# A change to a kernel

A Trainium2 kernel in raw Bass. Each change is traced through the code before it is run; then its result is given, and at the end why.

## The inputs

From the reference program:

~~~python
D_MODEL = 1024
BATCH = 1
SEQ = 256
DEPTH = 2
N_A = DEPTH // 2
N_B = DEPTH - N_A
N_DENSE = (DEPTH + 1) // 2
N_MOE = DEPTH // 2
GLA_HEADS = 4
GLA_DK = D_MODEL // 2 // GLA_HEADS
GLA_DV = D_MODEL // GLA_HEADS
GLA_QK = GLA_HEADS * GLA_DK
GLA_V = GLA_HEADS * GLA_DV
GLA_GATE_RANK = 16
GLA_GATE_NORM = 16.0
GLA_CHUNK = 64
GLA_IN = 2 * GLA_QK + GLA_V + GLA_GATE_RANK + GLA_V
SB_HEADS = 8
SB_HEAD_DIM = D_MODEL // SB_HEADS
SB_BLOCK = 128
FFN_DIM = 2816
N_EXPERTS = 8
TOP_K = 2
EXPERT_DIM = 3584
RMS_EPS = 1e-6
HEAD_DIM = 64
A_HEADS = 16
A_WIDTH = A_HEADS * HEAD_DIM
DILATED_PAIRS = ((128, 1), (512, 4), (2048, 16))
B_HEADS = D_MODEL // (2 * HEAD_DIM)
B_QK_WIDTH = 2 * B_HEADS * HEAD_DIM
B_V_DIM = 2 * HEAD_DIM
B_WIDTH = B_HEADS * B_V_DIM
IN_WIDTHS = (A_WIDTH, A_WIDTH, A_WIDTH, A_WIDTH,
             B_QK_WIDTH, B_QK_WIDTH, B_WIDTH, B_WIDTH,
             D_MODEL, D_MODEL)
IN_TOTAL = sum(IN_WIDTHS)
ROPE_THETA = 500000.0
ROPE_DIM = HEAD_DIM // 4
def setup_inputs(seed=0):
    out = dict(first_inputs(seed))
    for name, value in second_inputs(seed + 1).items():
        if name != "x":
            out[name + "_2"] = value
    return out
def setup_inputs(seed=0):
    import zlib
    import numpy as np
    out = dict(_drawn_inputs(seed))
    spreads = {}
    factors = {'norm_w_2': 3.996, 'lambda_k1_2': 3.127, 'subln_w_2': 8.0}
    for name, (base, spread) in spreads.items():
        noise = np.random.default_rng([zlib.crc32(name.encode()), seed]).standard_normal(out[name].shape)
        drawn = base * np.exp(spread * noise) if base else spread * noise
        out[name] = jnp.asarray(drawn.astype(out[name].dtype))
    for name, factor in factors.items():
        out[name] = (out[name] * factor).astype(out[name].dtype)
    return out
~~~

## The kernel

This version passes the check below. Parts that the changes do not touch are left out, as marked.

~~~python
import math
from contextlib import ExitStack, nullcontext
import concourse.bass as bass
from concourse import mybir
F32 = mybir.dt.float32
F32R = mybir.dt.float32r
I32 = mybir.dt.int32
ALU = mybir.AluOpType
ACT = mybir.ActivationFunctionType
AX = mybir.AxisListType.X
P = 128
D = 1024
S = 256
TT = S // P
KC = D // P
EPS = 1e-6
SUB_EPS = 1e-5
GLA_H, GLA_DK, GLA_DV, GLA_C, GLA_RANK = 4, 128, 256, 64, 16
# ... lines 19 to 24 left out
N_PAIRS = N_EXPERTS // 2
FC = 256
FFN_STEPS = FFN_DIM // FC
# ... lines 28 to 36 stand in the diff
A_H, A_HD = 16, 64
B_H, B_HD = 8, 64
NEG = -1e30
# ... lines 40 to 51 left out
G_HEAD = G_BGATE + GLA_H
# ... lines 53 to 62 left out
def room(ctx, nc, name, shape, dt=F32):
    tensor = ctx.enter_context(nc.sbuf_tensor(name, shape, dt))
    rest = -(-(-math.prod(shape[1:]) // 8) * 32) % LINE
    if rest:
        ctx.enter_context(nc.sbuf_tensor(name + "_rest", [P, rest // 4], F32))
    return tensor
class Sem:
    def __init__(self, nc, ctx, name):
        self.sem = ctx.enter_context(nc.semaphore(name))
        self.base = 0
# ... lines 73 to 76 left out
class Sems:
    def __init__(self, K, names):
        self.of = {}
        for n in names:
            shared = names[n] if isinstance(names, dict) else n
            if shared not in K.sems:
                K.sems[shared] = Sem(K.nc, K.ctx, shared)
            self.of[n] = K.sems[shared]
# ... lines 85 to 91 left out
class Stream:
    def __init__(self, nc, ctx, prefix, high, low):
        self.nc, self.ctx, self.prefix, self.high, self.low = nc, ctx, prefix, high, low
        self.rounded = ctx.enter_context(nc.semaphore(prefix + "rounded"))
        self.split = ctx.enter_context(nc.semaphore(prefix + "split"))
        self.rounded_first = ctx.enter_context(nc.semaphore(prefix + "rounded_first"))
        self.split_first = ctx.enter_context(nc.semaphore(prefix + "split_first"))
        self.used = ctx.enter_context(nc.semaphore(prefix + "used"))
        self.landing = {}
        self.landed = {}
        self.last = {}
        self.tiles = []
        self.parts = {}
        self.issued = 0
        self.cursor = {"act": 0, "dve": 0}
        self.taken = 0
        self.slot = 0
        self.first_half = None
        self.unsplit = 0
    def splits(self, number):
        return number - self.unsplit
    def sem(self, slot):
        if slot not in self.landing:
            self.landing[slot] = self.ctx.enter_context(self.nc.semaphore(f"{self.prefix}landed_{slot}"))
# ... lines 116 to 124 left out
        self.last[name] = n
# ... lines 126 to 128 left out
    def ahead(self):
# ... lines 130 to 147 left out
    def round_tile(self, act, place, memory, landed, value, before, first_half=None):
# ... lines 149 to 183 left out
def build(nc, I, out, stop=None, cap=CAP):
    with ExitStack() as ctx:
        K = Core()
        K.nc, K.I, K.ctx, K.cap = nc, I, ctx, cap
        K.block = ctx.enter_context(nc.Block())
        def sb(name, shape, dt=F32):
            return room(ctx, nc, name, shape, dt)
        K.h = sb("h", [P, TT, D])
        K.xT = (sb("xT_high", [P, KC, S], F32R), sb("xT_low", [P, KC, S], F32R))
        K.xn = sb("xn", [P, TT, D])
        K.ring = sb("ring", [P, RING, SLOT])
        high, low = sb("w_high", [P, SPLIT, SLOT], F32R), sb("w_low", [P, SPLIT, SLOT], F32R)
        K.consts = sb("consts_sb", [P, N_CONST])
        K.stat, K.sums, K.sums2 = sb("stat", [P, 4, TT]), sb("sums", [P, 2, TT]), sb("sums_again", [P, 2, TT])
        K.rstd, K.rstd1 = sb("rstd", [P, TT]), sb("rstd_first", [P, TT])
        K.bank = [ctx.enter_context(nc.psum_tensor(f"bank{i}", [P, 512], F32)) for i in range(8)]
        K.W = Stream(nc, ctx, "w_", high, low)
        K.s_x00, K.s_x01, K.s_half, K.s_x1, K.s_ident, K.s_consts, K.s_out = (ctx.enter_context(nc.semaphore(n)) for n in ("x_loaded_00", "x_loaded_01", "first_half_landed", "x_loaded_1", "ident_loaded", "consts_loaded", "out_stored"))
        K.mm, K.evac_act, K.evac_dve = (Sem(nc, ctx, n) for n in ("matmul", "evac_act", "evac_dve"))
        K.norm = {n: Sem(nc, ctx, n) for n in ("sumsq", "var", "std", "rstd", "xT_psum", "xT_high", "xT_low", "rowed", "sumsq2", "chain_norm", "std2",
                                               "h_scaled", "scaled_first", "scaled")}
        K.norm["chain"] = K.norm["chain_norm"]
        K.wr = tuple(sb("route_w_" + n, [P, KC, N_EXPERTS], F32R) for n in ("high", "low"))
        K.s_wr_high, K.s_wr_low = (ctx.enter_context(nc.semaphore("route_w_" + n)) for n in ("rounded", "rest"))
        K.gains_twice = sb("gains_twice", [P, KC])
        K.s_twice = ctx.enter_context(nc.semaphore("gains_twice"))
        K.w_router = sb("w_router", [P, KC, N_EXPERTS])
        K.s_router = ctx.enter_context(nc.semaphore("moe_router_loaded"))
        K.s_rows = ctx.enter_context(nc.semaphore("rows_loaded"))
        K.s_rowed = ctx.enter_context(nc.semaphore("rows_times_norm"))
        K.row_of_norm, K.row_last = sb("row_of_norm", [P, D]), sb("row_last", [P, D])
        K.lam_in = sb("lam_in", [P, 2, 4, B_HD])
        K.sems = {}
# ... lines 217 to 221 left out
        K.hy = K.sems
        K.const = lambda name: K.consts[:, C_AT[name][0]:C_AT[name][0] + C_AT[name][1]]
        K.ident = K.const("ident")
        K.gains = K.const("gains")
        K.slots = [(i, K.ring[:, i, :]) for i in range(RING)]
        before_hybrid = ctx.enter_context(ExitStack())
        wide = room(before_hybrid, nc, "ring_wide", [P, RING_WIDE - RING, SLOT], F32)
        K.slots_wide = K.slots + [(RING + i, wide[:, i, :]) for i in range(RING_WIDE - RING)]
        K.put = nc.dram_tensor("expert_rows", (TT * S, D), F32).ap()
        K.s_put = ctx.enter_context(nc.semaphore("rows_put"))
# ... lines 232 to 313 left out
def plan_proj(K, name, n, slots, head=False, given=0):
    at = list(range(K.W.taken, K.W.taken + given))
# ... lines 316 to 324 left out
    I, wide = K.I, K.slots_wide
    K.t_gla = plan_proj(K, "gla_in_tiles", 6, wide, True)
    K.t_gla_out = plan_proj(K, "gla_out_tiles", 2, wide, True)
    K.t_ffn = {u: K.W.plan(wide, tile_parts(I["ffn_tiles"][i])) for i, u in enumerate(step_order(FFN_STEPS))}
    K.t_sb = [K.W.plan(wide, tile_parts(I["sb_in_tiles"][2 * SB_BLOCKS[j][0] + half])) for j, half in tile_order(6, True)]
    K.t_sb_out = plan_proj(K, "sb_out_tiles", 2, wide, True)
    K.t_moe = len(K.W.tiles)
# ... lines 332 to 337 left out
class Turn:
    def __init__(self, K, targets, banks, ready, second=None):
        self.K, self.targets, self.banks, self.ready, self.nt = K, targets, banks, ready, len(targets)
        self.second = second
        self.base = {}
        for name, n in (("sumsq", 4), ("var", 1), ("std", 1), ("rstd", 1), ("xT_psum", 4), ("xT_high", 8 * self.nt), ("xT_low", 8 * self.nt)):
            sem = K.norm[name]
            self.base[name] = sem.base
            sem.close(n)
# ... lines 347 to 359 left out
        K = self.K
# ... lines 361 to 369 left out
    def act(self, act, n, ts=range(TT)):
        K = self.K
        for j, (_, dst) in enumerate(self.targets):
            for t in ts:
# ... lines 374 to 377 left out
                for c in range(4):
                    ins = K.nc.scalar.activation(self.piece(dst[0], n, t, c), self.bank(n, t, c)[:, c * P:(c + 1) * P], ACT.Copy,
                                                 scale=self.gain(j, n, c))
# ... lines 381 to 383 left out
        K = self.K
# ... lines 385 to 396 left out
        K = self.K
# ... lines 398 to 409 left out
        self.K.nc.vector.scalar_tensor_tensor(out=self.K.stat[:, 0, :], in0=self.K.sums[:, 0, :], scalar=EPS * D, in1=self.K.sums[:, 1, :],
                                              op0=ALU.add, op1=ALU.add).then_inc(self.K.norm["var"].sem, 1)
# ... lines 412 to 417 left out
class LastNorm(Turn):
    def __init__(self, K, ready, row):
        self.row = row
        Turn.__init__(self, K, [], (), ready)
        for name, n in (("rowed", 3), ("scaled_first", 2), ("scaled", 2)):
            sem = K.norm[name]
            self.base[name] = sem.base
    def times_row(self, dve, n, ts=range(TT)):
        K = self.K
# ... lines 427 to 434 left out
        K = self.K
# ... lines 436 to 440 left out
        K = self.K
        self.wait(dve, "rowed", 2)
        K.nc.vector.tensor_scalar(K.h[:, 1, 0:512], K.h[:, 1, 0:512], K.rstd[:, 1:2], None, ALU.mult).then_inc(K.norm["scaled"].sem, 1)
        K.nc.vector.scalar_tensor_tensor(out=K.h[:, 1, 512:D], in0=K.h[:, 1, 512:D], scalar=K.rstd[:, 1:2], in1=self.row[:, 512:D],
                                         op0=ALU.mult, op1=ALU.mult).then_inc(K.norm["scaled"].sem, 1)
class TurnTwice(Turn):
    def __init__(self, K, targets, banks, ready, row, second):
        Turn.__init__(self, K, targets, banks, ready, second)
        self.row, self.two = row, {}
        for name, n in (("rowed", 4), ("sumsq2", 4), ("chain", 6), ("std2", 1), ("h_scaled", 4)):
            sem = K.norm[name]
            self.base[name] = sem.base
            sem.close(n)
    def times_row(self, dve, n):
        K = self.K
# ... lines 456 to 461 left out
        K = self.K
# ... lines 463 to 467 left out
        K, n = self.K, 0
# ... lines 469 to 484 left out
        K = self.K
# ... lines 486 to 502 left out
        K = self.K
# ... lines 504 to 508 left out
    first = [(0, 0), (1, 0), (0, 1), (1, 1)] if head else [(0, 0), (0, 1), (1, 0), (1, 1)]
    return first + [(j, half) for j in range(2, n) for half in range(2)]
def project(K, blocks, lhs, dst=None, head=None, tail=None, lhs_ready=(), target=lambda j: 0, between=None, begun=0):
    nc, W = K.nc, K.W
    n, first = len(blocks), W.taken
# ... lines 514 to 516 left out
    add = dst is None
# ... lines 518 to 602 left out
def block_half(nc, bank, lhs, W, place, t, half, pe, number, turned=None, closed=False):
# ... lines 604 to 609 left out
        last = matmul3(nc, bank[:], tuple(x[:, kk, t * P:(t + 1) * P] for x in lhs), W.operand(place, slice(k * 512, (k + 1) * 512)),
                       start=(kk == 0), stop=(kk == KC - 1 or closed and k == 3), skip_group_check=closed)
    return last
def transposes(nc, K, bank, srcs, width=P):
    for j, src in enumerate(srcs):
        last = nc.tensor.transpose(bank[:, j * width:(j + 1) * width], src, K.ident)
    return last
def gla(K, head):
    nc, W, B = K.nc, K.W, K.bank
    first, first_out = K.t_gla[0], K.t_gla_out[0]
# ... lines 620 to 622 left out
    with ExitStack() as ctx:
        def sb(name, shape):
            return room(ctx, nc, name, shape, F32)
        def sem(name):
            return K.ctx.enter_context(nc.semaphore(name))
# ... lines 628 to 1044 left out
def ffn(K, head):
    nc, W, B = K.nc, K.W, K.bank
    N, first = FFN_STEPS, W.taken
    W.taken += 3 * N
    number = K.t_ffn
# ... lines 1050 to 1204 left out
        def sb(name, shape):
            return room(ctx, nc, name, shape, F32)
# ... lines 1207 to 1553 left out
class ExpertSems:
    def __init__(self, nc, ctx, prefix, stream, first, value, scattered_before, put=0, splits=None, free=None, hh_at=None, unsplit=None, memory=None):
        (self.sel, self.gath, self.xh, self.xg, self.silu, self.hid, self.tp, self.hh, self.hT, self.ya, self.yv, self.gps,
         self.gst, self.sc, self.add, self.half) = (
            ctx.enter_context(nc.semaphore(prefix + n)) for n in
            ("chosen", "gathered", "x_rounded", "x", "silu", "hidden", "hiddenT_psum", "hiddenT_rounded", "hiddenT", "y_act",
             "y_dve", "gateT_psum", "gateT", "scattered", "added", "y_half"))
        self.stream, self.first = stream, first
        self.value = value
        self.scattered_before = scattered_before
        self.put = put
        self.splits, self.free, self.hh_at, self.unsplit, self.memory = splits, free, hh_at, unsplit, memory
# ... lines 1566 to 1575 stand in the diff
            self.seq = [(kind, sum(k == kind for k in kinds[:i])) for i, kind in enumerate(kinds)]
        else:
# ... lines 1578 to 1592 stand in the diff
    STEPS = 2 * N
    order = step_order(STEPS)
    PER = len(order)
    number = {u: i for i, u in enumerate(order)}
# ... lines 1597 to 1603 stand in the diff
    done, slot_of, previous = [0.0], [None] * len(transfers), [None] * len(transfers)
    for u in range(len(transfers)):
        done.append(done[-1] + (FEW_TILE if narrow_at(u) else WIDE_TILE))
    free_at = lambda u: done[u + 1] if narrow_at(u) else done[max(0, u - SPLIT + 1)] + WIDE_TILE
    last_in = {}
    for v, u in enumerate(transfers):
        if v <= MOE_RING:
            slot = (CYCLE + (ONCE,))[v]
        elif v < PAIRS * PER:
# ... lines 1613 to 1619 left out
    with ExitStack() as ctx:
        def sb(name, shape, dt=F32):
            return room(ctx, nc, "moe_" + name, shape, dt)
# ... lines 1623 to 1625 left out
        posm = sb("slot_of", [P, TT, E + 2])
        gate = sb("gate", [P, TT, E + 2])
        table = sb("table", [1, 2 * E + 1], I32)
        by_place = sb("by_place", [P, 5 * TT * E])
        ahead = sb("ahead", [P, TT, E, E])
        placed = {n: by_place[:, i * TT * E:(i + 1) * TT * E].rearrange("p (t e) -> p t e", t=TT) for i, n in enumerate(("slot_of", "gate", "slot_over"))}
        placed_rows = by_place[:, 3 * TT * E:].rearrange("p (t e c) -> p t e c", t=TT, e=E)
# ... lines 1633 to 1644 stand in the diff
        picked = weighted[:, :, 0:E * E].rearrange("p t (n e) -> p t n e", n=E)
        summed = sb("gate_summed", [P, S])
        rows = K.xn
        xg = K.xT
        sg = sb("silu", [P, 2, FC])
        hid = sb("hidden", [P, 2, FC])
        hT = (sb("hiddenT_high", [P, 2, 2 * P], F32R), sb("hiddenT_low", [P, 2, 2 * P], F32R))
        with ExitStack() as same_place:
            stage = room(same_place, nc, "moe_stage", [P, TT, D])
# ... lines 1654 to 1662 left out
        runs = [None] * len(transfers)
# ... lines 1664 to 1681 left out
        def narrow_tile(n, u):
            n, u = over_tile(n, u)
            return n < PAIRS and rounds[n].narrow(order[u][1])
        split_tiles, last_at, made_splits, made_free = 0, {}, {}, {}
        for n in range(PAIRS + 1):
            for u in range(PER if n < PAIRS else SPLIT):
                at = n * PER + u
                made_splits[n, u] = first + split_tiles + (0 if narrow_tile(n, u) else 1)
                made_free[n, u] = last_at.get(at % SPLIT, first + at - SPLIT + 1)
                if not narrow_tile(n, u):
# ... lines 1692 to 1698 stand in the diff
        first_sel = K.sems["roped"]
        few_gathered, few_ready = K.sems["q_out"], K.sems["k_out"]
        def make_few_sel(dve):
            dve.wait_ge(experts_placed.sem, experts_placed.at(1))
            for t in range(TT):
                ins = nc.vector.tensor_scalar(sel[:, t, P:].rearrange("p (h n) -> p h n", h=2), slot_numbers[:, 0:FEW].unsqueeze(1).broadcast_to([P, 2, FEW]),
# ... lines 1705 to 1712 left out
        def few_gathered_act(act):
            act.wait_ge(few_gathered.sem, few_gathered.at(1))
            nc.scalar.activation(x_few.rearrange("p k n -> p (k n)"), B[2][:], ACT.Copy).then_inc(few_ready.sem, 1)
        def make_sel(dve, G, pair, slot_numbers, slot_of, first=False, r=plain):
            for t in range(TT):
                for q in range(1 if first else 2):
                    to, numbers = sel[:, t, q * P:(q + 1) * P], slot_numbers
                    if q and r.few:
                        to = to.rearrange("p (h n) -> p h n", h=2)
                        numbers = slot_numbers[:, 0:FEW].unsqueeze(1).broadcast_to([P, 2, FEW])
                    ins = nc.vector.tensor_scalar(to, numbers, slot_of[:, t, bass.ds(r.place(pair, q), 1)], None, ALU.is_equal)
                if t == 0 and first:
                    ins.then_inc(first_sel.sem, 1)
            ins.then_inc(G.sel, 1)
        GATHERED = (2, 3, 7, 6)
        def gather(pe, G, n, turned, width=2 * P, before=plain):
            pe.wait_ge(G.sel, n + 1)
            pe.wait_ge(K.s_xn, TT)
            for g, b in enumerate(GATHERED):
                if g == 1 and before.few:
                    pe.wait_ge(G.ya, 2 * before.place(n - 1, 1) + 2)
# ... lines 1734 to 1742 left out
        def gathered_act(act, G, n, narrow=False):
            for g, b in enumerate(GATHERED):
                act.wait_ge(G.gath, 4 * n + g + 1)
                if not narrow:
                    nc.scalar.activation(pair_of(xg[0], g), B[b][:], ACT.Copy).then_inc(G.xh, 1)
# ... lines 1748 to 1753 left out
                nc.scalar.activation(x_few[:, 2 * g:2 * g + 2, :], bank[:, :, P:P + FEW], ACT.Copy).then_inc(G.xh, 1)
        def gathered_dve(dve, G, n, narrow=False):
            for g, b in enumerate(GATHERED):
                dve.wait_ge(G.xh, 4 * n + g + 1)
                if not narrow:
                    nc.vector.tensor_tensor(pair_of(xg[1], g), B[b][:], pair_of(xg[0], g).bitcast(F32), ALU.subtract).then_inc(G.xg, 1)
# ... lines 1760 to 1779 stand in the diff
        def rest_of_tile(dve, G, n, u):
            at = G.first + u
            G.stream.rest_of_tile(dve, at % SPLIT, G.memory(n, u), G.splits(n, u))
        def turn_bank(s):
            return B[4][:, 0:S] if s == STEPS - 1 else B[6][:, (s % 2) * S:(s % 2 + 1) * S]
        def pe_run(pe, G, n, pair, first_step, late, put=(False, False), beside={}, r=plain):
            F = G.stream
            def few_gate_up(s, half):
                u = number["guB" if half else "guA", s]
                if half == 0:
                    if r.seq[s][1] == 0:
                        pe.wait_ge(*((G.xh, 4 * n + 4) if n else (few_ready.sem, few_ready.at(1))))
                    if s >= 2:
                        pe.wait_ge(G.hid, n * STEPS + s - 1)
# ... lines 1794 to 1801 left out
            def few_down(s):
                u, c = number["dn", s], r.seq[s][1]
                pe.wait_ge(*G.value(u, n))
                pe.wait_ge(G.hT, n * STEPS + s + 1)
# ... lines 1806 to 1813 left out
            def gate_up(s, half):
# ... lines 1815 to 1820 left out
                elif half == 0 and s >= 2:
                    pe.wait_ge(G.hid, n * STEPS + s - 1)
# ... lines 1823 to 1829 left out
            def turn(s):
                pe.wait_ge(G.hid, n * STEPS + s + 1)
                transposes(nc, K, turn_bank(s), [hid[:, s % 2, f * P:(f + 1) * P] for f in range(1 if r.narrow(s) else 2)]).then_inc(G.tp, 1)
            def down(s, halves=(0, 1)):
# ... lines 1834 to 1836 left out
                pe.wait_ge(G.hT, n * STEPS + s + 1)
# ... lines 1838 to 1848 left out
            def turn_sel(q):
                if G.scattered_before(r.place(n, q)):
                    pe.wait_ge(G.add, 4 * G.multiplied(n * 2 + q))
                pe.wait_ge(G.hid, n * STEPS + r.at[q, r.turn_at])
                last = transposes(nc, K, B[7], [weighted[:, t, :] for t in range(TT)])
                last.then_inc(G.gps, 1)
            def row_and_gate(q):
                if pair == 0:
                    pe.wait_ge(experts_placed.sem, experts_placed.at(2))
                pe.wait_ge(G.hid, n * STEPS + r.at[q, r.put_at[q]])
# ... lines 1859 to 1862 left out
            for s in range(STEPS):
# ... lines 1864 to 1868 left out
                gate_up(s, 1)
                if s == 0:
                    first_step()
# ... lines 1872 to 1877 stand in the diff
                    down(s - 1, (1,))
                elif s == STEPS - 1:
                    late()
                    turn(s)
                    down(s - 1)
                elif s:
                    down(s - 1)
                q, c = r.seq[s]
                if put[q] and c == r.put_at[q]:
# ... lines 1887 to 1890 left out
        def act_run(act, G, n, last_tile, late, put=(False, False), beside={}, r=plain):
            def used(kind, s):
                return n * PER + (G.first + number[kind, s] + 1)
# ... lines 1894 to 1896 left out
            def turned(s):
                act.wait_ge(G.tp, n * STEPS + s + 1)
                if s >= 2:
                    act.wait_ge(G.stream.used, used("dn", s - 2))
                if r.narrow(s):
                    nc.scalar.activation(hT_few[:, s % 2, :], turn_bank(s)[:, 0:P], ACT.Copy).then_inc(G.hT, 1)
                    return
                nc.scalar.activation(hT[0][:, s % 2, :], turn_bank(s), ACT.Copy).then_inc(G.hh, 1)
            def finished(q):
                m = r.place(n, q)
                act.wait_ge(G.half, m + 1)
                if put[q]:
                    if m >= 2:
                        act.wait_ge(K.s_put, 16 * (m - 1))
                    to, gate_of = stage[:, m % 2, :], slot_gates[:, q:q + 1]
                    if r.few and q:
                        act.wait_ge(G.stream.used, used("dn", r.last[q]))
                        nc.scalar.activation(to[:, 0:512], B[3][:], ACT.Copy, scale=gate_of).then_inc(G.ya, 2)
                        return
                    nc.scalar.activation(to[:, 0:512], B[0][:], ACT.Copy, scale=gate_of).then_inc(G.ya, 1)
                    act.wait_ge(G.stream.used, used("dn", r.last[q]))
                    nc.scalar.activation(to[:, 512:], B[1][:], ACT.Copy, scale=gate_of).then_inc(G.ya, 1)
# ... lines 1919 to 1924 stand in the diff
                nc.scalar.activation(y[0][:, 0:512], B[0][:], ACT.Copy, scale=slot_gates[:, q:q + 1]).then_inc(G.ya, 1)
                act.wait_ge(G.stream.used, used("dn", r.last[q]))
                nc.scalar.activation(y[0][:, 512:], B[1][:], ACT.Copy, scale=slot_gates[:, q:q + 1]).then_inc(G.ya, 1)
            for s in range(STEPS):
                q, c = r.seq[s]
                for done in range(2):
                    if s == r.last[done] + 2:
                        finished(done)
# ... lines 1933 to 1936 left out
                if put[q] and c == r.put_at[q] + 1:
                    act.wait_ge(G.gst, r.place(n, q) + 1)
                    nc.scalar.activation(slot_gates[:, q:q + 1], B[7][:, 1:2], ACT.Copy)
                if not put[q] and c == r.turn_at + 1:
                    act.wait_ge(G.gst, r.place(n, q) + 1)
                    nc.scalar.activation(summed[:], B[7][:, 0:S], ACT.Copy, accum_out=slot_gates[:, q:q + 1])
                split(number["guA", s])
                act.wait_ge(G.stream.used, used("guB", s))
                if s >= 2:
                    act.wait_ge(G.hid, n * STEPS + s - 1)
                gates = FC // 2 if r.narrow(s) else FC
                nc.scalar.activation(sg[:, s % 2, 0:gates], B[4 + s % 2][:, 0:gates], ACT.Silu).then_inc(G.silu, 1)
# ... lines 1949 to 1958 left out
        def dve_run(dve, G, n, pair, last_tile, first_step, third_step, late, put=(False, False), rows_in={}, r=plain):
# ... lines 1960 to 1966 left out
                nc.vector.tensor_tensor(hT[1][:, s % 2, :], turn_bank(s), hT[0][:, s % 2, :].bitcast(F32), ALU.subtract).then_inc(G.hT, 1)
            def weigh(q):
                for t in range(TT):
                    nc.vector.tensor_scalar(weighted[:, t, :], sel[:, t, q * P:(q + 1) * P], placed["gate"][:, t, bass.ds(r.place(pair, q), 1)], None, ALU.mult)
            def finished(q):
                dve.wait_ge(G.silu, n * STEPS + r.at[q, r.turn_at + 1] + 1)
                for half in range(2):
                    cols = slice(512 * half, 512 * (half + 1))
                    dve.wait_ge(G.ya, 2 * r.place(n, q) + half + 1)
                    nc.vector.scalar_tensor_tensor(out=y[1][:, cols], in0=B[half][:], scalar=slot_gates[:, q:q + 1], in1=y[0][:, cols].bitcast(F32),
                                                   op0=ALU.mult, op1=ALU.subtract).then_inc(G.yv, 1)
# ... lines 1978 to 1983 stand in the diff
                if s == 0:
                    first_step()
# ... lines 1986 to 1992 stand in the diff
                dve.wait_ge(G.silu, n * STEPS + s + 1)
                if s >= 2:
                    dve.wait_ge(G.tp, n * STEPS + s - 1)
                gates = FC // 2 if r.narrow(s) else FC
                nc.vector.tensor_tensor(hid[:, s % 2, 0:gates], sg[:, s % 2, 0:gates], B[4 + s % 2][:, gates:2 * gates], ALU.mult).then_inc(G.hid, 1)
                if s == STEPS - 1 and late is None:
                    turned(s)
                split(number["guB", s])
                if s == STEPS - 1 and late is not None:
                    late()
                    turned(s)
                if s:
                    split(number["dn", s - 1])
                q, c = r.seq[s]
                if put[q] and c == r.put_at[q]:
                    m = r.place(n, q)
                    dve.wait_ge(G.gps, m + 1)
                    if r.narrow(s):
                        nc.vector.scalar_tensor_tensor(out=row_of[:, m:m + 1], in0=B[7][:, 0:1], scalar=2.0, in1=K.const("row_at")[:, 4:5],
                                                       op0=ALU.mult, op1=ALU.add).then_inc(G.gst, 1)
                    else:
# ... lines 2014 to 2023 stand in the diff
            def then(ins):
                ins.then_inc(K.sems["chain"].sem, 1)
                K.sems["chain"].close(1)
                dve.wait_ge(K.sems["chain"].sem, K.sems["chain"].base)
            flat = lambda x: x.rearrange("p t e -> p (t e)")
            nc.vector.tensor_copy(row_gate[:, :, :, 1], gate[:, :, 0:E])
            then(nc.vector.tensor_tensor_scan(flat(count[:, 0]), K.const("count_on"), flat(chosen[:]), 0.0, ALU.mult, ALU.add))
            then(nc.vector.tensor_tensor(count[:, 1], count[:, 0], chosen[:], ALU.subtract))
            then(nc.vector.scalar_tensor_tensor(out=count[:, 0], in0=count[:, 1], scalar=float(S), in1=posm[:, :, 0:E], op0=ALU.mult, op1=ALU.subtract))
# ... lines 2033 to 2036 left out
        def place_experts(pool):
# ... lines 2038 to 2047 left out
            by_places(placed["slot_of"], posm[:, :, 0:E])
            pool.sem_inc(experts_placed.sem, 1)
            count_overflows(then)
            pool.wait_ge(rows_numbered.sem, rows_numbered.at(1))
            by_places(placed["gate"], gate[:, :, 0:E])
            for c in range(2):
                by_places(placed_rows[:, :, :, c], row_gate[:, :, :, c])
            then(nc.gpsimd.tensor_copy(placed["slot_over"][:, :, 0:E], placed["slot_of"][:, :, 0:E]))
# ... lines 2056 to 2062 stand in the diff
            nc.vector.tensor_tensor(hv, stage[:, t, half * 512:(half + 1) * 512], hv, ALU.add).then_inc(summed_rows.sem, 1)
        def add_block(dve, k, t):
            for half in range(2):
                add_rows(dve, k, t, half)
        add_at = lambda dve: {ROWS_AT[k] + t: (lambda k=k, t=t: add_block(dve, k, t)) for k in range(2) for t in range(TT)}
# ... lines 2068 to 2074 left out
        with nullcontext(K.block) as block:
            @block.gpsimd
            def _(pool):
                pool.wait_ge(K.s_ident, 80)
                place_experts(pool)
                for m in range(PUT):
                    pool.wait_ge(G.gst, m + 1)
                    pool.wait_ge(G.ya, 2 * m + 2)
                    if m:
                        pool.wait_ge(K.s_put, 16 * m)
                    to, rows_from, rows_to = (K.put.rearrange("r (h c) -> (r h) c", h=2), stage[:, m % 2, 0:512], 2 * TT * S) if m in NARROW else (K.put, stage[:, m % 2, :], TT * S)
# ... lines 2086 to 2088 left out
            def _(sync):
                def load(pair, u, src):
                    memory, name, _ = runs[pair * PER + u]
                    if previous[pair * PER + u] is None:
                        sync.dma_start(memory, src).then_inc(W.landing[name], 16)
                        return
                    n, v = divmod(previous[pair * PER + u], PER)
                    if narrow_tile(n, v):
                        sync.wait_ge(W.used, first + n * PER + v + 1)
                    else:
                        sync.wait_ge(W.split, made_splits[n, v])
                    sync.dma_start(memory, src).then_inc(W.landing[name], 16)
                W.issue(sync, first + EARLY)
                sync.wait_ge(K.sems["head_var"].sem, experts_numbered)
                for pair in range(PAIRS):
                    placed_expert = [0 if m == 1 else sync.value_load(table[0:1, E + 1 + m:E + 2 + m], min_val=0, max_val=E - 1) for m in range(2 * pair, 2 * pair + 2)]
                    for v in range(pair * PER if pair else EARLY, (pair + 1) * PER):
# ... lines 2106 to 2110 left out
                        if pair == PAIRS - 1 and u in [number["guA", ROWS_AT[k]] for k in range(2)]:
# ... lines 2112 to 2114 left out
                            else:
                                sync.wait_ge(K.s_put, 16 * PUT)
                            for t in range(TT):
                                rows_at = (k * TT + t) * P
                                sync.dma_start(stage[:, t, :], K.put[rows_at:rows_at + P, :]).then_inc(K.s_router, 16)
                for u in range(SPLIT):
                    load(PAIRS, u, next_tile(K, u))
                overflows["SP"] = overflowing(K, sync, table)
            @block.tensor
            def _(pe):
                gather(pe, G, 0, None, P)
                for pair in range(PAIRS):
# ... lines 2127 to 2133 stand in the diff
                for t in range(TT):
                    last = block_half(nc, B[t], K.xT, W, (first + PAIRS * PER) % SPLIT, t, 0, pe, G.splits(PAIRS, 0),
                                      lambda pair: tail.operand(pe, 0, t, 0, pair), closed=True)
                last.then_inc(W.used, 1)
            @block.scalar
            def _(act):
                gathered_act(act, G, 0, True)
                W.prepare(act, "act", first + SPLIT)
                for pair in range(PAIRS):
                    if pair == 1:
                        overflows["ACT"] = overflowing(K, act, table)
                    act_run(act, G, pair, *((PER + SPLIT, lambda: gathered_act(act, G, pair + 1, rounds[pair + 1].few)) if pair < PAIRS - 1 else (PER + 1, None)),
                            put=is_put(pair), beside={} if pair else {rounds[0].at[1, 0] - 1: few_gathered_act}, r=rounds[pair])
# ... lines 2147 to 2192 left out
def moe_overflow(K, tail, overflows, table, order, number, slots, run0, before, memory_after, make_sel, gather, gathered_act, gathered_dve, scatter, scattered,
                 round_tile, rest_of_tile, pe_run, act_run, dve_run):
    nc, PAIRS, PER = K.nc, N_PAIRS, len(order)
# ... lines 2196 to 2205 left out
    finished = K.ctx.enter_context(nc.semaphore("over_finished"))
# ... lines 2207 to 2218 left out
    with nullcontext(K.block) as block:
# ... lines 2220 to 2257 left out
        def _(act):
            def body(pair, n):
# ... lines 2260 to 2264 left out
                act.wait_ge(finished, n + 1)
                act.sem_inc(left, 1)
            def after():
                act.wait_ge(again_landed, 16 * SPLIT)
                for u in range(SPLIT):
                    nc.scalar.activation(F.high[:, (K.W.taken + u) % SPLIT, :], memory_after[u], ACT.Copy).then_inc(again_high, 1)
                for t in range(TT):
                    act.wait_ge(again_landed, 16 * SPLIT + t + 1)
                    for c in range(4):
                        last = nc.scalar.activation(tail.piece(K.xT[0], 0, t, c), tail.bank(0, t, c)[:, c * P:(c + 1) * P], ACT.Copy,
                                                    scale=tail.gain(0, 0, c))
# ... lines 2276 to 2278 left out
        def _(dve):
            def body(pair, n):
# ... lines 2281 to 2287 left out
                dve.sem_inc(finished, 1)
            def after():
# ... lines 2290 to 2292 left out
                for t in range(TT):
                    dve.wait_ge(again_high, SPLIT + t + 1)
                    for c in range(4):
                        last = nc.vector.scalar_tensor_tensor(out=tail.piece(K.xT[1], 0, t, c), in0=tail.bank(0, t, c)[:, c * P:(c + 1) * P],
                                                              scalar=tail.gain(0, 0, c), in1=tail.piece(K.xT[0], 0, t, c).bitcast(F32),
# ... lines 2298 to 2310 stand in the diff
        ex = sb("exp", [P, TT, E])
        st = sb("stat", [P, 3, TT])
        ct = sb("counts", [P, 7, E])
        s_xn, v, K.s_table = (K.ctx.enter_context(nc.semaphore("route_" + n)) for n in
                                         ("rows", "chain", "table"))
        r = Sems(K, dict(matmuls="values", chosen="weights", shifted="silu", exp="exp"))
        K.s_xn = s_xn
        counted, tabled, numbered = K.sems["roped_b"], K.sems["chain_b"], K.sems["head_var"]
        with nullcontext(K.block) as block:
# ... lines 2320 to 2323 left out
            def _(pe):
# ... lines 2325 to 2345 left out
                pe.wait_ge(r["chosen"], r.at("chosen", 1))
# ... lines 2347 to 2354 left out
            def _(act):
# ... lines 2356 to 2360 left out
                for t in range(TT):
                    nc.scalar.activation(K.xn[:, t, :], K.xn[:, t, :], ACT.Copy, scale=K.rstd[:, t:t + 1]).then_inc(s_xn, 1)
# ... lines 2363 to 2438 left out
    def count_overflows(then):
# ... lines 2440 to 2461 left out
class Beside:
    def __init__(self, K, blocks, dst, banks, lhs=None, unscaled=()):
        self.K, self.first, self.n, self.dst, self.banks, self.unscaled = K, K.W.taken, len(blocks), dst, banks, unscaled
        self.lhs = lhs or [K.xT] * self.n
        assert blocks[0] == self.first
        K.W.taken += 2 * self.n
        self.act_before, self.dve_before = K.evac_act.base, K.evac_dve.base
# ... lines 2469 to 2478 left out
    def act(self, act, v):
        K, j = self.K, v // 2
        if v % 2:
            act.wait_ge(K.mm.sem, K.mm.at(j + 1))
            K.nc.scalar.activation(self.dst(j, 0), self.banks[0][:], ACT.Copy,
                                   scale=1.0 if j in self.unscaled else K.rstd[:, 0:1]).then_inc(K.evac_act.sem, 1)
# ... lines 2485 to 2508 left out
def hybrid(K, layer, head):
# ... lines 2510 to 2531 left out
    with ExitStack() as ctx:
        attention = ctx.enter_context(ExitStack())
        def sb(name, shape, dt=F32, ctx=attention):
            return room(ctx, nc, f"hy{layer}_{name}", shape, dt)
# ... lines 2536 to 2538 left out
        ya = tuple(sb(f"yaT_{half}", [P, KC, S], F32R, ctx) for half in ("high", "low"))
        kT, qT = sb("kT", [P, KC, S]), sb("qT", [P, KC, S])
        sc = sb("sc", [P, 2, 2, W3])
# ... lines 2542 to 2601 left out
        with nullcontext(K.block) as block:
# ... lines 2603 to 2668 left out
            def _(act):
                def exp(h):
                    for t, cols in PARTS:
                        wait(act, "masked", 2 * h + t + 1)
                        nc.scalar.activation(sc[:, h % 2, 0, cols], sc[:, h % 2, 0, cols], ACT.Exp, bias=nm[:, h % 2, 0, t:t + 1],
                                             scale=-1.0, accum_out=den[:, t, h:h + 1]).then_inc(E["exp"].sem, 1)
# ... lines 2675 to 2699 left out
            def _(dve):
# ... lines 2701 to 2704 left out
                def mask(h):
# ... lines 2706 to 2708 left out
                    for t, cols in PARTS:
                        nc.vector.tensor_tensor_reduce(out=sc[:, h % 2, 0, cols], in0=B[SCORE_BANK[h % 2]][:, cols], in1=K.const("dilneg")[:, cols],
                                                       scale=-(A_HD ** -0.5), scalar=3e38, op0=ALU.add, op1=ALU.min,
# ... lines 2712 to 2786 left out
        with nullcontext(K.block) as block:
# ... lines 2788 to 2830 left out
            def _(act):
                def exp(h):
                    for m in range(2):
                        for t, cols in PARTS:
                            wait(act, "masked", 4 * h + 2 * m + t + 1)
                            nc.scalar.activation(sc[:, h % 2, m, cols], sc[:, h % 2, m, cols], ACT.Exp, bias=nm[:, h % 2, m, t:t + 1],
                                                 scale=-1.0, accum_out=den2[:, h % 2, m, t:t + 1]).then_inc(E["exp"].sem, 1)
# ... lines 2838 to 2867 left out
            def _(dve):
# ... lines 2869 to 2872 left out
                def mask(h):
                    if h >= 2:
                        wait(dve, "weights", h - 1)
                    for m in range(2):
                        wait(dve, "score", 2 * h + m + 1)
                        for t, cols in PARTS:
                            nc.vector.tensor_tensor_reduce(out=sc[:, h % 2, m, cols], in0=B[m][:, cols], in1=K.const("causal")[:, cols],
                                                           scale=-(B_HD ** -0.5), scalar=3e38, op0=ALU.add, op1=ALU.min,
# ... lines 2881 to 3186 left out
~~~

## The check

Each version is built for the chip and then run in the instruction-level simulator with its race detector on. The run must end, and the outputs must be finite and agree with the reference within bounds. A version can fail by a data race, a semaphore race, a deadlock, NaN or inf, wrong values, a read of memory that it has not written, or a refusal by the build. The simulator fills memory that was never written with NaN and refuses most reads of bytes that still belong to an earlier tile.

## Change 1, to the kernel above

~~~diff
--- before.py
+++ after.py
@@ -28,9 +28,10 @@
 MOE_STEPS = EXPERT_DIM // FC
 CAP = P
 FEW = P // 2
-RANK_AT = (4, 0, 2, 5, 1, 6, 3, 7)
-NARROW = (0, 2, 4, 6)
-FEW_BY = {0: 24, 2: 24, 4: 24, 6: 18}
+RANK_AT = (4, 0, 2, 5, 1, 6, 7, 3)
+NARROW = (0, 2, 4, 7)
+FEW_BY = {0: 24, 2: 24, 4: 24}
+LAST_ROUND = (0, 0, 1) * 7 + (1,) * 7
 LEAD = 2
 NORM_AT = 24
 EARLY = 14
@@ -1566,10 +1567,13 @@
     def multiplied(self, m):
         return m - self.put if self.put else m
 class Round:
-    def __init__(self, few_by=None, lead=0):
+    def __init__(self, few_by=None, lead=0, kinds=None):
         N = MOE_STEPS
-        self.few = few_by is not None
-        if self.few:
+        self.few = few_by is not None or kinds is not None
+        self.few_last = kinds is not None
+        if self.few_last:
+            self.seq = [(kind, sum(k == kind for k in kinds[:i])) for i, kind in enumerate(kinds)]
+        elif self.few:
             span = few_by - lead
             done = [i * N // span for i in range(span + 1)]
             kinds = [0] * lead + [done[i + 1] - done[i] for i in range(span)] + [0] * (2 * N - few_by)
@@ -1578,15 +1582,17 @@
             self.seq = [(i // N, i % N) for i in range(2 * N)]
         self.at = {step: i for i, step in enumerate(self.seq)}
         self.last = [self.at[q, N - 1] for q in range(2)]
-        self.second = 0 if self.few else 1
+        self.second = 0 if self.few and not self.few_last else 1
         self.turn_at = 5 if self.few else 2
+        self.weigh_at = (1, 3 if self.few_last else 1)
         self.put_at = (8, 4) if lead else (6, 6)
-        assert not self.few or self.at[1, self.put_at[1]] < self.at[0, self.put_at[0]]
+        assert not self.few or self.few_last or self.at[1, self.put_at[1]] < self.at[0, self.put_at[0]]
     def narrow(self, s):
         return self.few and self.seq[s][0] == 1
     def place(self, n, q):
-        return n * 2 + (1 - q if self.few else q)
+        return n * 2 + (1 - q if self.few and not self.few_last else q)
 SCATTERED = ((6, 0, 0), (7, 1, 0), (2, 0, 1), (3, 1, 1))
+SCATTERED_INSIDE = ((0, 0, 0), (2, 1, 0), (1, 0, 1), (7, 1, 1))
 def moe(K, head):
     nc, W, B = K.nc, K.W, K.bank
     E, N, PAIRS = N_EXPERTS, MOE_STEPS, N_PAIRS
@@ -1597,7 +1603,7 @@
     assert PER % SPLIT == 0
     LATE = [slot for slot in CYCLE if slot >= SPLIT]
     LAST = PAIRS * PER - 2 * len(LATE)
-    rounds = [Round(FEW_BY.get(2 * n), 0 if n else LEAD) for n in range(PAIRS)]
+    rounds = [Round(FEW_BY.get(2 * n), 0 if n else LEAD, LAST_ROUND if n == PAIRS - 1 else None) for n in range(PAIRS)]
     narrow_at = lambda u: u < PAIRS * PER and rounds[u // PER].narrow(order[u % PER][1])
     early = [u for u in range(PER) if not narrow_at(u)][:EARLY]
     transfers = early + [u for u in range(PAIRS * PER + SPLIT) if u not in early]
@@ -1633,12 +1639,15 @@
         place_of = ahead[:, 0]
         sel = sb("sel", [P, TT, 2 * P])
         selT = sb("selT", [P, S], F32R)
+        with ExitStack() as same_place:
+            logitsT = room(same_place, nc, "route_logitsT", [E, S], F32)
+        selT_few = sb("selT_few", [P, S])
         slot_gates = sb("slot_gates", [P, 2])
         chosen = sb("chosen", [P, TT, E])
         count = sb("count", [P, 2, TT, E])
         row_gate = sb("row_and_gate", [P, TT, E, 2])
         row_of = sb("row_of_slot", [P, E], I32)
-        PUT = E - 1
+        PUT = E - 2
         summed_rows = K.sems["score"]
         rows_summed = summed_rows.at(4 * TT)
         weighted = sb("sel_weighted", [P, TT, P])
@@ -1692,7 +1701,7 @@
                     split_tiles += 1
                     last_at[at % SPLIT] = first + at + 1
         wide_steps = [sum(not rounds[i // STEPS].narrow(i % STEPS) for i in range(n)) for n in range(PAIRS * STEPS + 1)]
-        G = ExpertSems(nc, K.ctx, "moe_", W, first, lambda u, n: (W.landing[runs[n * PER + u][1]], runs[n * PER + u][2]), lambda m: m > PUT, PUT,
+        G = ExpertSems(nc, K.ctx, "moe_", W, first, lambda u, n: (W.landing[runs[n * PER + u][1]], runs[n * PER + u][2]), lambda m: False, PUT,
                        splits=lambda n, u: made_splits[over_tile(n, u)], free=lambda n, u: made_free[over_tile(n, u)], hh_at=lambda n, s: wide_steps[n * STEPS + s + 1], unsplit=narrow_tile, memory=lambda n, u: runs[n * PER + u][0])
         is_put = lambda pair: tuple(rounds[pair].place(pair, q) < PUT for q in range(2))
         slot_numbers = K.const("slots")
@@ -1760,20 +1769,26 @@
                     continue
                 nc.vector.tensor_tensor(xg[1][:, 2 * g:2 * g + 2, 0:P], B[b][:].rearrange("p (k n) -> p k n", k=2)[:, :, 0:P],
                                         xg[0][:, 2 * g:2 * g + 2, 0:P].bitcast(F32), ALU.subtract).then_inc(G.xg, 1)
-        def scatter(pe, G, m):
+        def scatter(pe, G, m, to=SCATTERED):
             pe.wait_ge(G.gst, m + 1)
-            for b, t, half in SCATTERED:
+            for b, t, half in to:
                 pe.wait_ge(G.yv, 2 * G.multiplied(m) + half + 1)
                 for i in range(2):
                     last = nc.tensor.matmul(B[b][:], selT[:, t * P:(t + 1) * P], y[i][:, half * 512:(half + 1) * 512], start=(i == 0), stop=(i == 1))
                 last.then_inc(G.sc, 1)
-        def scattered(dve, G, m):
-            for i, (b, t, half) in enumerate(SCATTERED):
+        def scatter_few(pe, G, m):
+            pe.wait_ge(G.add, 4)
+            pe.wait_ge(G.ya, 2 * m + 1)
+            for b, t, half in SCATTERED:
+                nc.tensor.matmul(B[b][:], selT_few[FEW * half:FEW * (half + 1), t * P:(t + 1) * P], stage[FEW * half:FEW * (half + 1), 0, 0:512],
+                                 start=True, stop=True).then_inc(G.sc, 1)
+        def scattered(dve, G, m, to=SCATTERED):
+            for i, (b, t, half) in enumerate(to):
                 dve.wait_ge(G.sc, 4 * G.multiplied(m) + i + 1)
                 hv = K.h[:, t, half * 512:(half + 1) * 512]
                 nc.vector.tensor_tensor(hv, B[b][:], hv, ALU.add).then_inc(G.add, 1)
         experts_numbered = K.sems["head_var"].at(1)
-        count_overflows = route(K, posm, gate, chosen, table, ahead, place_of, head, lambda dve: make_sel(dve, G, 0, slot_numbers[:, 0:P], posm, True))
+        count_overflows = route(K, posm, gate, chosen, table, ahead, place_of, logitsT, head, lambda dve: make_sel(dve, G, 0, slot_numbers[:, 0:P], posm, True))
         def round_tile(act, G, n, u):
             at = G.first + u
             G.stream.round_tile(act, at % SPLIT, G.memory(n, u), *G.value(u % PER, n + u // PER), G.free(n, u))
@@ -1872,6 +1887,9 @@
                 if s == N + 1 and not put[0] and not r.few:
                     pe.wait_ge(G.hT, n * STEPS + N + 1)
                     scatter(pe, G, n * 2)
+                if r.few_last and s == r.last[0] + 3:
+                    pe.wait_ge(G.gst, 2 * n + 2)
+                    scatter(pe, G, 2 * n, SCATTERED_INSIDE)
                 if s == STEPS - 1 and late is None:
                     down(s - 1, (0,))
                     turn(s)
@@ -1919,6 +1937,12 @@
                     return
                 if G.scattered_before(r.place(n, q)):
                     act.wait_ge(G.sc, 4 * G.multiplied(r.place(n, q)))
+                if r.few_last and q:
+                    act.wait_ge(G.sc, 4)
+                    act.wait_ge(G.silu, n * STEPS + r.at[q, r.turn_at + 1] + 1)
+                    act.wait_ge(G.stream.used, used("dn", r.last[q]))
+                    nc.scalar.activation(stage[:, 0, 0:512], B[3][:], ACT.Copy, scale=slot_gates[:, q:q + 1]).then_inc(G.ya, 1)
+                    return
                 if G.put:
                     act.wait_ge(summed_rows.sem, rows_summed)
                 act.wait_ge(G.silu, n * STEPS + r.at[q, r.turn_at + 1] + 1)
@@ -1978,6 +2002,10 @@
             for s in range(STEPS):
                 if s == N + 1 and not put[0] and not r.few:
                     finished(0)
+                if r.few_last and s == r.last[0] + 3:
+                    finished(0)
+                if r.few_last and s == r.last[0] + 4:
+                    scattered(dve, G, 2 * n, SCATTERED_INSIDE)
                 if s:
                     turned(s - 1)
                 split(number["guA", s])
@@ -1986,7 +2014,7 @@
                 if s == N + 1 and not put[0] and not r.few:
                     scattered(dve, G, n * 2)
                 q, c = r.seq[s]
-                if c == 1 and not put[q]:
+                if c == r.weigh_at[q] and not put[q]:
                     weigh(q)
                 if s in rows_in:
                     rows_in[s]()
@@ -2014,10 +2042,10 @@
                         nc.vector.tensor_tensor(row_of[:, m:m + 1], B[7][:, 0:1], K.const("row_at")[:, 2:3], ALU.add).then_inc(G.gst, 1)
                 if not put[q] and c == r.turn_at:
                     dve.wait_ge(G.gps, r.place(n, q) + 1)
-                    nc.vector.tensor_scalar(selT[:], B[7][:, 0:S], 0.0, None, ALU.is_gt).then_inc(G.gst, 1)
+                    nc.vector.tensor_scalar((selT_few if r.few_last and q else selT)[:], B[7][:, 0:S], 0.0, None, ALU.is_gt).then_inc(G.gst, 1)
                 if s == r.at[r.second, r.put_at[r.second] if put[r.second] else r.turn_at]:
                     third_step()
-            if not put[r.second]:
+            if not put[r.second] and not r.few_last:
                 finished(r.second)
             split(number["dn", STEPS - 1])
         def rows_and_gates(dve):
@@ -2056,7 +2084,7 @@
             for m in NARROW:
                 ins = nc.gpsimd.tensor_scalar(placed["slot_over"][:, :, m:m + 1], placed["slot_of"][:, :, m:m + 1], float(CAP - FEW), None, ALU.add)
             ins.then_inc(experts_placed.sem, 1)
-        ROWS_AT = {0: 22, 1: 26}
+        ROWS_AT = {0: 8, 1: 13}
         def add_rows(dve, k, t, half):
             dve.wait_ge(K.s_router, 16 + 32 * (k + 1))
             hv = K.h[:, t, half * 512:(half + 1) * 512]
@@ -2127,7 +2155,7 @@
                     pe_run(pe, G, pair, pair, lambda: None, (lambda: gather(pe, G, pair + 1, pair * STEPS + STEPS - 1, P + FEW, before=rounds[pair])) if pair < PAIRS - 1 else None,
                            put=is_put(pair), beside={} if pair else {rounds[0].at[1, 0] - 1: few_gather}, r=rounds[pair])
                 overflows["PE"] = overflowing(K, pe, table)
-                scatter(pe, G, E - 1)
+                scatter_few(pe, G, E - 1)
                 tail.pe(pe, 0)
                 for _ in range(2):
                     nc.tensor.matmul(B[1][:, 0:2 * P], K.const("ones"), slot_numbers, start=True, stop=True)
@@ -2298,13 +2326,12 @@
                                                               op0=ALU.mult, op1=ALU.subtract)
                     last.then_inc(again_low, 1)
             each(dve, overflows["DVE"], body, after)
-def route(K, posm, gate, ch, table, ahead, place_of, head, choose):
+def route(K, posm, gate, ch, table, ahead, place_of, lgT, head, choose):
     nc, B, E = K.nc, K.bank, N_EXPERTS
     with ExitStack() as ctx:
         def sb(name, shape):
             return room(ctx, nc, "route_" + name, shape, F32)
         lg = sb("logits", [P, TT, E])
-        lgT = sb("logitsT", [E, S])
         s_lgT = K.ctx.enter_context(nc.semaphore("route_logitsT"))
         tie = sb("tie", [P, TT, E, E])
         rank = sb("rank", [P, TT, E])
~~~

### Trace

1. Hunks in order.
- Constants: place 7 becomes narrow instead of 6; `LAST_ROUND`.
- `Round`: `few_last`, `second`, `weigh_at`, `place`; `SCATTERED_INSIDE` on banks 0, 2, 1, 7.
- `rounds[3]` takes `LAST_ROUND`.
- `logitsT` moves into a closed scope, `selT_few` [128, 256] fp32 follows; `PUT` = 6.
- `scattered_before` is always False in the main run.
- `scatter`/`scattered` take `to`; new `scatter_few` (`selT_few`, `stage`, banks 6, 7, 2, 3).
- `route` receives `logitsT`.
- PE, ACT, DVE: inside scatter of place 6; ACT writes `stage[:, 0, 0:512]`; `selT_few` written.
- `ROWS_AT` {0: 8, 1: 13}; final `scatter_few`.

2. Round 3: N = 3584/256 = 14, STEPS = 28, base n·STEPS = 84. Wide step c sits at s = 0,1,3,4,6,7,...,18,19; narrow at 2,5,8,11,14,17,20,21..27. So `last` = [19, 27], `place` = 6 (q=0), 7 (q=1), both not put. `at[0,1]`=1, `at[1,3]`=11, `at[0,5]`=7, `at[0,6]`=9, `at[1,5]`=17, `at[1,6]`=20. `multiplied` gives 0 and 1.

3. Does `weigh(1)` overwrite `weighted` under `turn_sel(0)`? `weigh(0)` at s=1 precedes `hid`; PE waits `G.hid, 84 + 7`. `weigh(1)` is at s=11, after DVE's `dve.wait_ge(G.gps, 7)` at s=7, which the transposes themselves increment. `turn_sel(1)` waits `hid` 101, later than s=11. Ordered both ways.

4. Counts. `gps`/`gst`: places 0–5 give 6, place 6 gives 7 at s=7, place 7 gives 8 at s=17; ACT waits 7 at s=9 and 8 at s=20. `ya`: 12 after six places, `finished(0)` at s=21 gives 13, 14; the new narrow branch gives 15, and `scatter_few` waits 2·7+1 = 15. `yv`: DVE `finished(0)` at s=22 gives 1, 2; `scatter` waits 1, 1, 2, 2. `sc`: inside 1–4, `scatter_few` 5–8; `scattered(6)` waits 1–4, place 7 would wait 5–8. `add` reaches 4 at s=23 and `scatter_few` waits 4. The trailing `scattered` call and the tail's waits on `add` are left out; the passing version ended at 4, this one at 8.

5. Bank 7 between `turn_sel(0)` and `turn_sel(1)`. The old `pe.wait_ge(G.add, ...)` is gone. DVE reads `B[7]` at s=7, ACT at s=9 before its `Silu`. `turn_sel(1)` waits `hid` 101 (step 16), which follows `silu` of step 16, issued after ACT's read on a queue that the Trainium skill, "PSUM — Partial Sum Buffer", states is strict FIFO. Closed through `silu` → `hid`.

6. The inside scatter writes `B[7]` at s=22. Last readers: DVE `selT_few` at s=17, covered by the new `pe.wait_ge(G.gst, 2 * n + 2)` = 8; ACT `summed` at s=20, before `silu` 20. PE at s=22 has passed `pe.wait_ge(G.hid, n * STEPS + s + 1)` for turn 20 or 21 (≥ 105), which DVE raises only after `G.silu` 105; the `yv` waits also follow `ya` from s=21. Covered.

7. It writes `B[0]`, `B[1]`. ACT reads `B[0]` (ya 13), DVE reads it after `ya` 13 and raises `yv` 1, PE waits 1. For `B[1]`: ya 14, `yv` 2, PE waits 2. The wide downs ended with step 19; narrow downs evacuate from `B[3]`, as the put branch `if r.few and q` shows. `B[2]` was last read by `gathered_act`/`gathered_dve` for round 3, and PE's first steps wait on `G.xh`; the `xg` wait is in left-out lines. No printed access to banks 0, 1, 2, 7 lies between s=22 and DVE's reads at s=23.

8. Deadlock around s=21–23? PE at 22 needs `yv`; DVE `finished(0)` at the head of s=22 needs `silu` 84+9+1 and `ya` 13, 14. ACT `finished(0)` at s=21 needs `half` 7 and `used("dn", 19)`, which PE issues in s=20 as `down(s - 1)`, and `rows_summed`. DVE at s=23 waits `sc` 1–4; the PE scatter comes after `gate_up(22, 1)`, which needs only `hid` of step 20 and narrow tiles, and before `down(21)`. No cycle appears.

9. Rows. `K.s_put` reaches 16·6 = 96 once `ya` 12 is met; round 2's last `finished` (its wide q=0, last step 27) lies in left-out lines after or across the round edge. Sync waits 96 at `guA` 8, loads `stage`, DVE adds at s=8, 9 (k=0) and 13, 14 (k=1), waiting `s_router` 48 and 80. The k=1 wait before reloading `stage` is left out. Tiles up to step 12 are issued before it, so DVE can reach s=9. `rows_summed` (8) arrives at s=14, before ACT needs it at s=21.

10. Do `y` and `stage` share bytes? `stage` is made in `same_place`, and `finished` waits `summed_rows` before writing `y`, which points to an alias; the lines are left out. The new write to `stage[:, 0, 0:512]` waits `G.sc, 4`: all four inside matmul groups that read `y` have completed. DVE's earlier accesses to `stage` and `y` precede `yv`, hence `sc`. ACT then waits `used("dn", 27)` for `B[3]`. `scatter_few` reads those same bytes under the name `stage` after `ya` 15.

11. `scatter_few` banks. `B[3]`: ACT's read is the instruction that raises `ya` 15. `B[2]`, `B[7]`: DVE reads covered by `add` 4. `B[6]`: last `turn_bank` use is s=26, read by ACT before `hT`, which `few_down(26)` waits for; step 27 turns in `B[4]`. `selT_few`: `gst` 8 was awaited at s=22.

12. Row tiles. With K=64, half 0 runs at partitions 0–63 into banks 6, 7 and half 1 at 64–127 into banks 2, 3. The Trainium skill, "TensorE: Matmul & The Clock Gate", requires the tile row to match where both operands start; both start at `FEW * half`. The PSUM warning concerns different row tiles writing one bank; here every matmul has its own. Both operands are fp32, output 512 columns, `start=True`.

13. Values. `make_sel` duplicates the 64 slot numbers for `q and r.few`, so `selT_few` rows 0–63 and 64–127 hold the same selection. The put path views narrow rows as `"r (h c) -> (r h) c"` from 512 columns over 128 partitions, so partition half h holds output columns h·512 onward; `scatter_few` pairs them with `SCATTERED`'s `half`. `place(3, 1)` = 7 matches `NARROW`; `RANK_AT` swaps its last two entries accordingly. Place 6 is no longer put; zero-fill or skipping of its `K.put` rows depends on lines that are left out.

14. `selT_few` on `logitsT`'s bytes. `logitsT` is used in `route` before the routing table exists; `selT_few` is first written at round 3, s=17, on all 128 partitions and 256 columns, behind the `table` → load → `used` chain. Each name is written before it is read. Space: 1 KiB moves from `route` to `moe`; the total cannot be formed.

15. Weighing: the new waits on `gst`, `add`, `ya` and `sc` meet counts from step 4, and no printed line shows a fault. The riskiest new access is the inside scatter into `B[7]` and `B[1]`, closed by `pe.wait_ge(G.gst, 2 * n + 2)` and the `yv` waits, then ACT's `stage` write, closed by `act.wait_ge(G.sc, 4)`. The open points are the tail's waits and the unput rows of place 6, both unseen. A pass is expected.

Verdict before the run: it passes the check (chance of passing: 62 in 100).

### Result

The version passed the check. It also gave the right result on a Trainium2 chip.

## Why change 1 passed

A near version failed with a data race:

~~~text
PsumBankConflict: PSUM bank conflict (core 0): DVE READ(bank3) and the earlier Activation READ(bank3) both use PSUM bank 3, partitions 0-31, and nothing orders them: the earlier instruction is Activation instruction #947 and engine DVE is only synchronized with Activation instructions through #946.
Prior Instruction I-11790 : ACT Activation wait:S[w_used]>=401 out=[dt.float32@moe_stage_set:[[2048, 128], [1, 256]]] in=[dt.float32@bank3_set:[[512, 128], [1, 256]], 0, dt.float32@moe_slot_gates_set+1:[[2, 128], [1, 1]], 0] func=ActivationFunctionType.Copy  update:S[moe_y_act]++1
[cut]
~~~

From that version to this one:

~~~diff
--- before.py
+++ after.py
@@ -1780,5 +1780,4 @@
             pe.wait_ge(G.add, 4)
             pe.wait_ge(G.ya, 2 * m + 1)
-            pe.wait_ge(G.yv, 3)
             for b, t, half in SCATTERED:
                 nc.tensor.matmul(B[b][:], selT_few[FEW * half:FEW * (half + 1), t * P:(t + 1) * P], stage[FEW * half:FEW * (half + 1), 0, 0:512],
@@ -1943,5 +1942,5 @@
                     act.wait_ge(G.silu, n * STEPS + r.at[q, r.turn_at + 1] + 1)
                     act.wait_ge(G.stream.used, used("dn", r.last[q]))
-                    nc.scalar.activation(stage[:, 0, 0:256], B[3][:, 0:256], ACT.Copy, scale=slot_gates[:, q:q + 1]).then_inc(G.ya, 1)
+                    nc.scalar.activation(stage[:, 0, 0:512], B[3][:], ACT.Copy, scale=slot_gates[:, q:q + 1]).then_inc(G.ya, 1)
                     return
                 if G.put:
@@ -1996,9 +1995,4 @@
             def finished(q):
                 dve.wait_ge(G.silu, n * STEPS + r.at[q, r.turn_at + 1] + 1)
-                if r.few_last and q:
-                    dve.wait_ge(G.sc, 4)
-                    dve.wait_ge(G.stream.used, G.first + n * PER + number["dn", r.last[q]] + 1)
-                    nc.vector.tensor_scalar(stage[:, 0, 256:512], B[3][:, 256:512], slot_gates[:, q:q + 1], None, ALU.mult).then_inc(G.yv, 1)
-                    return
                 for half in range(2):
                     cols = slice(512 * half, 512 * (half + 1))
@@ -2052,5 +2046,5 @@
                 if s == r.at[r.second, r.put_at[r.second] if put[r.second] else r.turn_at]:
                     third_step()
-            if not put[r.second]:
+            if not put[r.second] and not r.few_last:
                 finished(r.second)
             split(number["dn", STEPS - 1])
~~~

The fragile spot is the evacuation of `B[3]` for narrow place 7. The rule comes from the Trainium skill, "PSUM — Partial Sum Buffer": two engines must not access one bank × quadrant at once, even when both only read and their columns are disjoint. The message applies the same rule.

Here ACT alone evacuates the bank, with `nc.scalar.activation(stage[:, 0, 0:512], B[3][:], ...)`, which raises `G.ya` to 15. `if not put[r.second] and not r.few_last:` keeps DVE out of `finished(1)`. `scatter_few` overwrites `B[3]` only after `pe.wait_ge(G.ya, 2 * m + 1)`, which is 15. `scattered` reads a bank only after the matmul's `G.sc`.

The near version split the evacuation. ACT read `B[3][:, 0:256]`, which is I-11790 with 256 columns into `moe_stage`. DVE read `B[3][:, 256:512]`. The message is cut before naming the DVE instruction, but the only other printed DVE read of the bank after that point, in `scattered`, follows `G.sc` and therefore `ya` 15, so this read is the partner. Both waited on `G.sc, 4` and on the same `used` count, and DVE's new branch had no `G.ya` wait. Its `G.silu` wait, and its `used` wait through the `G.hT` that `few_down` awaits, reach only ACT work before that read, which fits "synchronized ... through #946". `pe.wait_ge(G.yv, 3)` ordered PE only.

By the skill page, overlapping reads on a chip raise `PSUM_COLLISION` and return wrong data; the near version on a chip is not run.

The trace in hindsight. Step 11 decided it: "ACT's read is the instruction that raises `ya` 15". The final step ranked `B[7]` and `B[1]` above it, and no step traced `and not r.few_last`. Without that line DVE would wait for `ya` 16, while the printed increments end at 15 (not run).

Step 5 is false in "The old `pe.wait_ge(G.add, ...)` is gone": the line stands, and its old guard `m > PUT` with `PUT` = 7 was false for places 0–7, so the main run lost no wait.

Steps 7, 9, 10 and 13 rested on left-out lines; step 9 guessed which `k` takes the `K.s_put` wait. The result settles the tail's waits and place 6's unput rows for these inputs.

To carry over. When a change gives a PSUM bank a new evacuation, list every engine that reads the bank and find the semaphore between each pair. Splitting the columns between ACT and DVE behind a common wait on PE orders neither against the other.
